# A change to a kernel

A Trainium2 kernel in Tile. Each change is traced through the code before it is run; then its result is given, and at the end why.

## The inputs

From the reference program:

~~~python
D_MODEL = 1024
BATCH = 1
SEQ = 512
DEPTH = 2
DEC_BATCH = 8
DEC_SEQ = 16
PAST_LEN = 512
CHUNK = 64
QBLOCK = 128
N_BRANCH = 4
BRANCH_W = D_MODEL // N_BRANCH
CONV_W = BRANCH_W
CONV_K = 3
DIFF_HEADS = 4
DIFF_DH = BRANCH_W // (2 * DIFF_HEADS)
DIFF_VD = 2 * DIFF_DH
DIFF_QK = DIFF_HEADS * 2 * DIFF_DH
DIFF_V = DIFF_HEADS * DIFF_VD
FOX_HEADS = 4
FOX_DH = BRANCH_W // FOX_HEADS
FOX_QKV = FOX_HEADS * FOX_DH
POOL_WINDOWS = (2, 4, 8, 16)
POOL_GROUPS = 4
POOL_W = BRANCH_W
POOL_GC = POOL_W // POOL_GROUPS
POOL_HIST = 15
D_FF = ((8 * D_MODEL + 3 * 256 - 1) // (3 * 256)) * 256
IN_SPLITS = (CONV_W, CONV_W, CONV_W, DIFF_QK, DIFF_QK, DIFF_V, FOX_QKV, FOX_QKV, FOX_QKV, FOX_HEADS, POOL_W)
N_IN = 3 * CONV_W + 2 * DIFF_QK + DIFF_V + 3 * FOX_QKV + FOX_HEADS + POOL_W
NEG_INF = -1e30
kernel_name = 'hybrid_streaming_encoder_step'
_drawn_inputs = setup_inputs
def setup_inputs(seed: int = 0) -> dict:
    key = jax.random.key(seed)
    ks = jax.random.split(key, 24)
    nrm = jax.random.normal
    f32 = jnp.float32
    return {
        'x_prompt': nrm(ks[0], (BATCH, SEQ, D_MODEL), f32),
        'x_sample': nrm(ks[1], (DEC_BATCH, DEC_SEQ, D_MODEL), f32),
        'cache_diff_k': nrm(ks[2], (DEPTH, DEC_BATCH, PAST_LEN, DIFF_HEADS, 2, DIFF_DH), f32),
        'cache_diff_v': nrm(ks[3], (DEPTH, DEC_BATCH, PAST_LEN, DIFF_HEADS, DIFF_VD), f32),
        'cache_fox_k': nrm(ks[4], (DEPTH, DEC_BATCH, PAST_LEN, FOX_HEADS, FOX_DH), f32),
        'cache_fox_v': nrm(ks[5], (DEPTH, DEC_BATCH, PAST_LEN, FOX_HEADS, FOX_DH), f32),
        'cache_fox_lf': jax.nn.log_sigmoid(3.0 + nrm(ks[6], (DEPTH, DEC_BATCH, PAST_LEN, FOX_HEADS), f32)),
        'state_conv': nrm(ks[7], (DEPTH, DEC_BATCH, CONV_K - 1, CONV_W), f32),
        'state_pool': nrm(ks[8], (DEPTH, DEC_BATCH, POOL_HIST, POOL_W), f32),
        'g_norm': 1.0 + 0.05 * nrm(ks[9], (DEPTH, 4, D_MODEL), f32),
        'w_in': nrm(ks[10], (DEPTH, D_MODEL, N_IN), f32) * D_MODEL ** -0.5,
        'b_forget': jnp.linspace(1.0, 4.0, FOX_HEADS, dtype=f32)[None] + 0.1 * nrm(ks[11], (DEPTH, FOX_HEADS), f32),
        'conv_w': nrm(ks[12], (DEPTH, CONV_K, CONV_W), f32) * CONV_K ** -0.5,
        'lambda_qk': 0.1 * nrm(ks[13], (DEPTH, 4, DIFF_DH), f32),
        'diff_subln': 1.0 + 0.05 * nrm(ks[14], (DEPTH, DIFF_VD), f32),
        'pool_w': nrm(ks[15], (DEPTH, POOL_GROUPS, POOL_GC, POOL_GC), f32) * POOL_GC ** -0.5,
        'pool_scale': 1.0 + 0.05 * nrm(ks[16], (DEPTH, POOL_W), f32),
        'w_branch': nrm(ks[17], (DEPTH, N_BRANCH, BRANCH_W, D_MODEL), f32) * BRANCH_W ** -0.5,
        'w_gate': nrm(ks[18], (DEPTH, N_BRANCH, D_MODEL, D_MODEL), f32) * D_MODEL ** -0.5,
        'b_gate': 0.01 * nrm(ks[19], (DEPTH, N_BRANCH, D_MODEL), f32),
        'w_out': nrm(ks[20], (DEPTH, D_MODEL, D_MODEL), f32) * D_MODEL ** -0.5,
        'w_ffn_in': nrm(ks[21], (DEPTH, D_MODEL, 2 * D_FF), f32) * D_MODEL ** -0.5,
        'w_ffn_out': nrm(ks[22], (DEPTH, D_FF, D_MODEL), f32) * D_FF ** -0.5,
    }
def setup_inputs(seed=0):
    import zlib
    import numpy as np
    out = dict(_drawn_inputs(seed))
    spreads = {}
    factors = {'lambda_qk': 2.732, 'b_gate': 8.0}
    for name, (base, spread) in spreads.items():
        noise = np.random.default_rng([zlib.crc32(name.encode()), seed]).standard_normal(out[name].shape)
        drawn = base * np.exp(spread * noise) if base else spread * noise
        out[name] = __import__('jax').numpy.asarray(drawn.astype(out[name].dtype))
    for name, factor in factors.items():
        out[name] = (out[name] * factor).astype(out[name].dtype)
    return out
~~~

## The kernel

This version passes the check below. Parts that the changes do not touch are left out, as marked.

~~~python
import math
from collections import deque
from contextlib import ExitStack
import concourse.bass as bass
import concourse.tile as tile
from concourse import mybir
from concourse._compat import with_exitstack
F32 = mybir.dt.float32
F32R = mybir.dt.float32r
AF = mybir.ActivationFunctionType
ALU = mybir.AluOpType
AX = mybir.AxisListType
L = 2
D = 1024
T = 640
TP = 512
NS = 8
TD = 16
PAST = 512
KEYS = PAST + TD
DFF = 2816
NJ = DFF // 128
HT = T // 2
CUT = 384
NEG = -1e30
BIG = 3.0e38
NSLOT = 33
ORDER = [0, 1, 2, 3, "v", 4, 5, 6, 7, 9, 10, 8, 11, 12, 13, 14, 15]
PACE = [2.2] * 16 + [1.8] * 16 + [1.8] + [3.6] * 8 + [5] * 9
# ... lines 30 to 35 stand in the diff
C_D = C_ID + 128
C_DD = C_D + 512
C_CM = C_DD + KEYS
C_R = C_CM + 384
C_BD = C_R + 64
C_BF = C_BD + 16
C_QS = C_BF + 8
C_IW = C_QS + 2
C_IV = C_IW + 2
C_CV = C_IV + 32
C_SL = C_CV + 2
C_END = C_SL + 2
M_BG, M_CW, M_PS, M_SL, M_BFG, M_LQ, M_END = 0, 32, 38, 40, 104, 108, 236
@with_exitstack
def encoder_step(ctx: ExitStack, tc: tile.TileContext, I, O):
    nc = tc.nc
    V, A, G, PE, SP = nc.vector, nc.scalar, nc.gpsimd, nc.tensor, nc.sync
    cpool = ctx.enter_context(tc.tile_pool(name="const", bufs=1))
    hpool = ctx.enter_context(tc.tile_pool(name="big", bufs=1))
    spool = ctx.enter_context(tc.tile_pool(name="slots", bufs=1))
    wpool = ctx.enter_context(tc.tile_pool(name="weights", bufs=2))
# ... lines 57 to 69 left out
    def alloc(dt=F32):
        i = free_slots.pop(0)
        low[0] = min(low[0], len(free_slots))
        t = spool.tile([128, T], dt, tag=f"s{i}", name=nm("s"))
        slot_of[id(t)] = (i, t)
        return t
    def free(*ts):
        for t in ts:
            i, _ = slot_of.pop(id(t))
            free_slots.append(i)
    def stat(n, tag):
        return tpool.tile([128, n], F32, tag=tag, name=nm(tag))
    def psD():
        return psd.tile([128, 2, 512], F32, tag="D", name=nm("D"))
    def psS():
        return pss.tile([128, 512], F32, tag="S", name=nm("S"))
    def psT():
        return pst.tile([128, 512], F32, tag="T", name=nm("T"))
    def psO():
        return pso.tile([128, 512], F32, tag="O", name=nm("O"))
    def f32(ap):
        return ap.bitcast(F32)
    def copy(out, in_, scale=1.0):
        A.activation(out=out, in_=in_, func=AF.Copy, scale=scale)
    def sub(out, a, b):
        V.tensor_tensor(out=out, in0=a, in1=b, op=ALU.subtract)
    def split(hi, lo, src, scale=None):
        if scale is None:
            copy(hi, src)
            sub(lo, src, f32(hi))
        else:
            copy(hi, src, scale)
            V.scalar_tensor_tensor(out=lo, in0=src, scalar=scale, in1=f32(hi), op0=ALU.mult, op1=ALU.subtract)
    late = deque()
    credit = [0.0]
    def defer(fn, cost):
        late.append((fn, cost))
    def drain(budget):
        credit[0] = min(credit[0] + budget, budget)
        while late and credit[0] > 0.0:
            fn, cost = late.popleft()
            credit[0] -= cost
            fn()
    def defer_split(hi, lo, src, done=None):
        def low():
            sub(lo, src, f32(hi))
            if done:
                done()
        defer(lambda: copy(hi, src), 0.4)
# ... lines 119 to 121 left out
    def after(delay, fn):
        uid[0] += 1
        timers.append((now[0] + delay, uid[0], fn))
        timers.sort(key=lambda x: x[:2])
# ... lines 126 to 129 left out
    def step_late():
        if late:
            late.popleft()[0]()
        elif timers:
# ... lines 134 to 138 left out
    def need(cond):
        while not cond():
            assert step_late()
    cst = I["consts"]
    def const(name, off, n, rows=128):
        t = cpool.tile([128, n], F32, tag=name, name=name)
        SP.dma_start(out=t[:rows], in_=cst[:rows, off:off + n])
        return t
    def late_consts():
        s = alloc()
        SP.dma_start(out=s[:, :384], in_=cst[:, C_CM:C_CM + 384])
        def fin():
            copy(cm, s[:, :384])
            copy(identr, ident)
            free(s)
        after(4.0, fin)
    xs = [dpool.tile([5, 128, D], F32, tag=f"xs{i}", name=f"xs{i}") for i in range(3)]
    xsrc = [I["x"], xs[0], xs[1], xs[2]]
    fsc = dpool.tile([4, T], F32, tag="fsc", name="fsc")
    chunks = []
    for l in range(L):
        for c in ORDER:
            if c == "v":
                chunks += [((k, l, i), I["w_v"][l, g, i], 1032, "n") for g, k in enumerate(("vd", "vf")) for i in range(2)]
# ... lines 163 to 168 stand in the diff
                        chunks.append((("g", l, ph, b, f), I["w_gate"][l, min(ph, 1), b, f], 1024, "n"))
                    if b == bs[0] and f > 0:
                        n = 256 * len(bs)
                        chunks.append((("b", l, ph, f - 1), I["w_branch"][l, min(ph, 1), f - 1, :, 256 * bs[0]:256 * bs[0] + n], n, "n"))
        for h, c in ((0, 0), (0, 1), (1, 0), (0, 2), (1, 1), (1, 2), (0, 3), (1, 3)):
            chunks.append((("o", l, h, c), I["w_out"][l, h, c], 1024, "nx"[h]))
        for j in range(NJ):
            if j < J0 or j % 2 == 0:
# ... lines 177 to 183 stand in the diff
            chunks.append((("fo", l, 1, c), I["w_fo"][l, 1, c], 1024, "x" if c >= 7 else "n"))
# ... lines 185 to 195 stand in the diff
    lpos = {i: n for n, i in enumerate(loads)}
    raw_t, hl_t = {}, {}
    ptr = {"dma": 0, "split": 0}
    ext = {}
    def w_dma(upto):
        while ptr["dma"] <= min(upto, len(loads) - 1):
            i = loads[ptr["dma"]]
            _, src, n, _ = chunks[i]
            t = wpool.tile([128, 1032], F32, tag="raw", name=nm("raw"))
            SP.dma_start(out=t[:, :n], in_=src)
            raw_t[i] = t
            ptr["dma"] += 1
    def w_done(i):
        raw_t.pop(i)
        w_dma(lpos[i] + 2)
    low_part = []
    def flush(E=V):
        while low_part:
            lo, raw, hi, done = low_part.pop(0)
            E.tensor_tensor(out=lo, in0=raw, in1=hi, op=ALU.subtract)
            if done:
                done()
    def w_split(upto):
        while ptr["split"] <= min(upto, len(subs) - 1):
# ... lines 220 to 227 stand in the diff
                w_dma(lpos[i])
                src = raw_t[i][:, off:off + n]
                done = (lambda i=i: w_done(i)) if end else None
            if kind == "x":
                ext[key[0]](key, raw_t[i])
                flush()
                w_done(i)
            else:
                hi = wpool.tile([128, 516], F32R, tag="whi", bufs=4, name=nm("whi"))
                lo = wpool.tile([128, 516], F32R, tag="wlo", bufs=4, name=nm("wlo"))
                copy(hi[:, :n], src)
                low_part.append((lo[:, :n], src, f32(hi[:, :n]), done))
                hl_t[j] = (hi, lo)
            ptr["split"] += 1
    def w_ahead(key, p, n=2):
        j = sidx[key, p]
        while n > 0 and j + 1 < len(subs):
            j += 1
            if subs[j][5] != "x":
                n -= 1
        w_split(j)
    def w_sub(key, p=0, ahead=2):
        j = sidx[key, p]
        w_split(j)
        flush()
        w = hl_t.pop(j)
        if ahead:
            w_ahead(key, p, ahead)
        return w
    gbc = I["g_norm"]
    def load_g(l, i):
        ts = []
        for h in range(2):
            t = alloc()
            SP.dma_start(out=t[:, :512], in_=gbc[l, i, h * 512:(h + 1) * 512].partition_broadcast(128))
            ts.append(t)
        return ts
    def load_x(src, t):
        ts = []
        for h in range(2):
            s = alloc()
            SP.dma_start(out=s[:, :512], in_=src[t, :, h * 512:(h + 1) * 512])
            ts.append(s)
        return ts
    def rstd_of(ssum, n, out):
        G.tensor_tensor(out=out, in0=ssum, in1=mhalf[:, :n], op=ALU.pow)
    def norm1(xh, gs):
        st = stat(2, "st")
        jk = alloc()
        for h in range(2):
            A.activation(out=jk[:, :512], in_=xh[h][:, :512], func=AF.Square, scale=1.0 / 32.0, accum_out=st[:, h:h + 1])
        free(jk)
        ms = stat(1, "ms")
        V.tensor_scalar(out=ms, in0=st[:, 0:1], scalar1=st[:, 1:2], scalar2=EPS, op0=ALU.add, op1=ALU.add)
# ... lines 282 to 284 left out
        for h in range(2):
            s = alloc()
            V.scalar_tensor_tensor(out=s[:, :512], in0=xh[h][:, :512], scalar=r, in1=gs[h][:, :512], op0=ALU.mult, op1=ALU.mult)
# ... lines 288 to 300 left out
    def dense_k(Dt, w, kk, x, k, halves, start, stop, cut=HT):
        whv, wlv = (t[:, kk * 128:(kk + 1) * 128] for t in w)
        xh, xl = x
        for pi, (a, b) in enumerate(((whv, xh), (whv, xl), (wlv, xh))):
            for h in halves:
                c0, c1 = (0, cut) if h == 0 else (cut, T)
                PE.matmul(Dt[:, h, :c1 - c0], a, b[:, k, c0:c1], start=(start and pi == 0), stop=(stop and pi == 2))
# ... lines 308 to 312 left out
    def dense_steps(Dt, key, x):
        for k in range(8):
            if k % 4 == 0:
                w = w_sub(key, k // 4)
            dense_k(Dt, w, k % 4, x, k, (0, 1), k == 0, k == 7)
            if k < 7:
                yield 0.5
    def ab_start(keys, x, hooks, evac_fn):
        w = []
        Ds = [psD(), psD()]
        for i in range(2):
            w.append([w_sub(keys[i], p, 0) for p in range(2)])
            if i == 0:
                w_split(sidx[keys[1], 1])
# ... lines 327 to 334 left out
    def v2(t):
        return t.rearrange("p (a b) -> p a b", a=2)
# ... lines 337 to 339 left out
    x_first = [load_x(I["x"], t) for t in range(2)]
# ... lines 341 to 343 left out
    G.memset(mhalf, -0.5)
    one1 = cpool.tile([128, 1], F32, tag="one1", name="one1")
    G.memset(one1, 1.0)
    x_first.append(load_x(I["x"], 2))
    def vtile(i):
        return hpool.tile([128, 512], F32, tag=f"V{i}", name=nm("V"))
    w_dma(0)
    x_first.append(load_x(I["x"], 3))
    w_dma(1)
    x_first.append(load_x(I["x"], 4))
    tabD = const("tabD", C_D, 512)
    tabDD = const("tabDD", C_DD, KEYS)
    identr = cpool.tile([128, 128], F32R, tag="identr", name="identr")
    cm = cpool.tile([128, 384], F32R, tag="cm", name="cm")
    summ = const("summ", C_R, 64)
    sm = const("small", C_BD, C_END - C_BD)
    def smv(off, n):
# ... lines 361 to 366 stand in the diff
            return stat(c, "m"), stat(c, "nm"), stat(c, "z"), stat(c, "rz")
        def blocks(ps, p, nb):
            for j in range(nb):
                PE.transpose(ps[:, j * 128:(j + 1) * 128], p[:, j * 128:(j + 1) * 128], ident)
        def finish_tok(o, kidx, t):
            ps = psT()
            for c in range(2):
                PE.transpose(ps[:, c * 128:(c + 1) * 128], o[:, c * 128:(c + 1) * 128], ident)
            pv = ps[:, :256].rearrange("p (c n) -> p c n", c=2)
            split(S.Ohi[:, kidx:kidx + 2, t * 128:(t + 1) * 128], S.Olo[:, kidx:kidx + 2, t * 128:(t + 1) * 128], pv)
        def diff_norm(o, n, t0, rows=128):
            g = n // 64
            box = {}
            ov = o[:rows, :n].rearrange("p (h e) -> p h e", h=g)
            def one():
                sq = alloc()
                V.tensor_tensor(out=sq[:rows, :n], in0=o[:rows, :n], in1=o[:rows, :n], op=ALU.mult)
                s4 = stat(g, "s4")
                V.tensor_reduce(out=s4[:rows], in_=sq[:rows, :n].rearrange("p (h e) -> p h e", h=g), axis=AX.X, op=ALU.add)
                free(sq)
                m4 = stat(g, "m4")
                V.tensor_scalar(out=m4[:rows], in0=s4[:rows], scalar1=1.0 / 64.0, scalar2=EPS, op0=ALU.mult, op1=ALU.add)
                r4 = stat(g, "r4")
                G.tensor_tensor(out=r4[:rows], in0=m4[:rows], in1=mhalf[:rows, :g], op=ALU.pow)
# ... lines 391 to 394 left out
            after(t0, one)
            after(t0 + 1.5, two)
        def ready(kidx):
            S.ready[kidx] = S.ready.get(kidx, 0) + 1
        def finish_prompt(kidx, norm):
# ... lines 400 to 412 left out
            for t in range(4):
                after(t0 + 0.75 * t, lambda t=t: turned(t))
        class Unit:
            def load(u):
                pass
            def prep(u):
                pass
            def fin(u):
                pass
            def soft(u):
                pass
# ... lines 424 to 427 left out
        class DiffPrompt(Unit):
            def __init__(u, i, h):
                u.i, u.h = i, h
            def scores(u):
# ... lines 432 to 443 left out
                for c in range(2):
                    V.tensor_tensor_reduce(out=u.p[c][:, :nk], in0=pss_[c][:, :nk], in1=tabD[:, 512 - nk:512], op0=ALU.add, op1=ALU.max,
                                           scale=1.0, scalar=-BIG, accum_out=m[:, c:c + 1])
# ... lines 447 to 489 left out
        class FoxPrompt(Unit):
# ... lines 491 to 497 left out
            def scores(u):
# ... lines 499 to 501 left out
                m, nmx, _, _ = softmax_stats(1)
# ... lines 503 to 505 left out
                lo = n - 256
# ... lines 507 to 510 left out
                V.tensor_tensor_reduce(out=u.p[:, :nk], in0=ps[:, :nk], in1=S.nfk[h][:, :nk], op0=ALU.add, op1=ALU.max,
                                       scale=1.0, scalar=-BIG, accum_out=m)
# ... lines 513 to 560 left out
        def prep_k(kraw, ksmp, b):
            out = []
            for f in range(2):
                raw, hi, lo = kraw[f], alloc(F32R), alloc(F32R)
# ... lines 565 to 571 left out
        def split_v(vs):
            out = []
            for t in vs:
                hi, lo = alloc(F32R), alloc(F32R)
# ... lines 576 to 654 left out
        class DiffDecode(Decode):
# ... lines 656 to 668 left out
            def scores(u):
                pss_ = [psS(), psS()]
                for f in range(2):
                    hi, lo = u.kk[f]
# ... lines 673 to 750 left out
        def put(n, piece, fn, first=False):
# ... lines 752 to 783 left out
    def layer(l, Htag, Otag, hT, first_units):
        S = Layer()
        S.late = None
        S.pd = {}
        last = l == L - 1
        sml = cpool.tile([128, M_END], F32, tag="sml", name=nm("sml"))
        SP.dma_start(out=sml, in_=I["small"][l])
        hist = alloc()
        SP.dma_start(out=hist[:, :272], in_=I["hist"][l])
        lam_init = 0.8 - 0.6 * math.exp(-0.3 * l)
        S.Ohi, S.Olo = big(Otag + "h"), big(Otag + "l")
        hi, lo = hT
        Vt = [vtile(t) for t in range(5)]
        S.V = Vt
        lfx = cpool.tile([128, 5, 4], F32, tag="lfx", name=nm("lfx"))
        hb = cpool.tile([128, 32], F32, tag="hb", name=nm("hb"))
        S.hb = hb
        S.sml = sml
# ... lines 802 to 830 left out
        def ev_ac(Dt, f):
# ... lines 832 to 840 left out
            part = {}
# ... lines 842 to 846 left out
            def add(i):
                o = 2 - i
                w = part[i]
                G.tensor_tensor(out=y[:, o:640], in0=y[:, o:640], in1=w[:, o:640], op=ALU.add)
                free(w)
# ... lines 852 to 868 left out
        def ev_pu(Dt, f):
# ... lines 870 to 885 left out
            def double():
                cur, w = st["cur"], st["w"]
                dst = st["spare"] or pair()
# ... lines 889 to 913 left out
            def parts(i):
# ... lines 915 to 933 left out
        def pool_mm(f):
            dh, dl = S.pd.pop(f)
            wh, wl = S.pw[:, f * 128:(f + 1) * 128], S.pw[:, 256 + f * 128:256 + (f + 1) * 128]
            for h in range(2):
# ... lines 938 to 940 left out
                split(S.Ohi[:, 6 + f, h * HT:(h + 1) * HT], S.Olo[:, 6 + f, h * HT:(h + 1) * HT], ps[:, :HT],
                      scale=sml[:, M_PS + f:M_PS + f + 1])
# ... lines 943 to 953 left out
        def ev_qk(Dt, f, kind):
            raw = alloc()
            scale = 1.0
            if kind[1] == "q":
                scale = smv(C_QS + f, 1) if kind == "dq" else 0.125
# ... lines 959 to 962 left out
            dst = S.__dict__.setdefault(kind, {})
# ... lines 964 to 973 left out
            def stack(key, rows, n, last):
                t = alloc(F32R)
                for i, (which, r) in enumerate(rows):
                    src = f32(hl[which][r:r + n, :512])
# ... lines 978 to 1000 left out
        def evac_in(c, Dt):
            if c in evac:
                fn, f = evac[c]
                fn(Dt, f)
            else:
                kind = {1: "dq", 2: "dk", 6: "fq", 7: "fk"}[c // 2]
                ev_qk(Dt, c % 2, kind)
        def v_unit(key, grp):
            o, tt, d0, d1 = psO(), psT(), psD(), psD()
            acc = [o[:, :258], tt[:, :258], d0[:, 0, :258], d1[:, 0, :258], d1[:, 1, :258]]
            for c in range(4):
                wh, wl = (w.rearrange("p (k n) -> p k n", k=2) for w in w_sub((key, l, c // 2), c % 2))
                for kk in range(2):
                    k = 2 * c + kk
                    for t in range(5):
                        xh, xl = hi[:, k, t * 128:(t + 1) * 128], lo[:, k, t * 128:(t + 1) * 128]
# ... lines 1017 to 1020 left out
            for t in range(5):
# ... lines 1022 to 1024 left out
                dst = O["dv" if grp == 0 else "fv"][l, t * 128:(t + 1) * 128]
                after(1.0 + t, lambda t=t, dst=dst: SP.dma_start(out=dst, in_=Vt[t][:, 256 * grp:256 * grp + 256]))
            yield
        def forget():
# ... lines 1029 to 1031 left out
            a, e, s, s2, p = (w[:, i * n:(i + 1) * n] for i in range(5))
# ... lines 1033 to 1059 left out
        def foxd_setup():
# ... lines 1061 to 1073 left out
            def parts():
# ... lines 1075 to 1092 left out
        S.foxd_setup = foxd_setup
        S.fsc = fsc
        S.nfk = {}
        def unit_in(c):
            Dt = psD()
            yield from dense_steps(Dt, ("in", l, c), hT)
            evac_in(c, Dt)
            yield
        def p0():
# ... lines 1102 to 1104 left out
            for c in ORDER[2:7]:
                if c == "v":
                    yield from v_unit("vd", 0)
                    yield from v_unit("vf", 1)
                    forget()
                else:
                    yield from unit_in(c)
        def p1a():
            for c in ORDER[7:]:
                yield from unit_in(c)
                if c == ORDER[7]:
                    S.vslot, S.vslot2 = alloc(F32R), alloc(F32R)
                    split(S.vslot[:, :512], S.vslot2[:, :512], Vt[4])
# ... lines 1118 to 1120 left out
        S.merged = []
        S.ready = {}
        S.att = None
        def demand(kidx):
            while S.ready.get(kidx, 0) < 2:
                if S.ready.get(kidx, 0) < 2 and not step_late():
                    next(S.att)
        def gates(ph):
            bs = PHASES[ph]
            brs = [(0, 3, 1, 2)[2 * min(ph, 1) + b] for b in bs]
            def branch(f, tg):
                wb = [w[:, :256 * len(bs)].rearrange("p (b k c) -> p b k c", k=2, c=128) for w in w_sub(("b", l, ph, f))]
                for b, br in enumerate(brs):
                    if br in (1, 2):
                        demand(2 * br)
                    Dt = psD()
                    c = 0
                    for k in range(2):
                        for w, x in ((wb[0], S.Ohi), (wb[0], S.Olo), (wb[1], S.Ohi)):
                            for h in range(2):
                                PE.matmul(Dt[:, h, :HT], w[:, b, k, :], x[:, 2 * br + k, h * HT:(h + 1) * HT], start=(c == 0), stop=(c == 5))
                            c += 1
                    flush()
                    V.scalar_tensor_tensor(out=v2(tg[b]), in0=v2(tg[b]), scalar=1.0, in1=Dt[:, :, :HT], op0=ALU.add, op1=ALU.mult)
                def gather():
                    acc = mp.get(f)
                    for t in tg:
                        if acc is None:
                            acc = mp[f] = t
                        else:
                            V.tensor_tensor(out=acc, in0=acc, in1=t, op=ALU.add)
                            free(t)
                def emit():
                    mh, ml = alloc(F32R), alloc(F32R)
                    split(mh, ml, mp[f], scale=0.5)
                    free(mp.pop(f))
                    S.merged.append((mh, ml))
# ... lines 1158 to 1163 stand in the diff
                for b, br in zip(bs, brs):
                    Dt = psD()
                    yield from dense_steps(Dt, ("g", l, ph, b, f), hT)
                    t = alloc()
                    A.activation(out=v2(t), in_=Dt[:, :, :HT], func=AF.Tanh, scale=0.5, bias=hb[:, 8 * br + f:8 * br + f + 1])
                    tg.append(t)
                    yield
# ... lines 1171 to 1180 stand in the diff
                w = w or 0.5
                flush()
                tick(w)
                drain((1.3 if S.att is None else 0.8) * w)
                cr += w
                while S.att is not None and cr > 0.0:
                    c = next(S.att, None)
                    if c is None:
                        S.att = None
                    else:
                        cr -= c
        first_units(evac_in)
        drive(p0())
        S.att = attention(l, S)
# ... lines 1195 to 1201 stand in the diff
            def accs(h):
                a, b = psD(), psD()
                return [psO(), psT(), b[:, 0, :], a[:, 0, :], (a, b)[h][:, 1, :]]
            def mm(ps, t, k, w, first, last):
                ah, al = lhs(k, t)
                wh, wl = w
                for pi, (a, b) in enumerate(((ah, wh), (ah, wl), (al, wh))):
                    PE.matmul(ps, a, b, start=(first and pi == 0), stop=(last and pi == 2))
            gs = load_g(l, gi)
            acc = accs(0)
            for n, k in enumerate(order):
                ahead(n)
                w = w_sub((key, l, 0, k // 2), k % 2)
# ... lines 1215 to 1219 left out
            for t in range(5):
                V.tensor_tensor(out=mix[t], in0=acc[t], in1=gs[0][:, :512], op=ALU.mult)
                A.activation(out=jk[:, :512], in_=acc[t], func=AF.Square, scale=1.0 / 32.0, accum_out=st0[:, t:t + 1])
            free(jk, gs[0])
            acc = accs(1)
            for c in h1_chunks:
                for kk in range(2):
                    w = w_sub((key, l, 1, c), kk)
                    for t in range(5):
                        mm(acc[t], t, 2 * c + kk, [v[:, :512] for v in w], c == 0 and kk == 0, False)
                    rel(key, 2 * c + kk)
            nx = nxt["first"]
            if nx:
                w_split(sidx[nx[0], 1])
# ... lines 1234 to 1238 left out
            def scaled(t):
                s1 = stat(1, "s1")
                jk, y = alloc(), alloc()
                A.activation(out=jk[:, :512], in_=acc[t], func=AF.Square, scale=1.0 / 32.0, accum_out=s1)
                V.tensor_tensor(out=y[:, :512], in0=acc[t], in1=gs[1][:, :512], op=ALU.mult)
                free(jk)
                ms = stat(1, "ms")
                V.tensor_scalar(out=ms, in0=s1, scalar1=st0[:, t:t + 1], scalar2=EPS, op0=ALU.add, op1=ALU.add)
# ... lines 1247 to 1249 left out
            def update(t):
                x = xt[t]
                y, r = ys.pop(t)
                for h, m in enumerate((mix[t], y[:, :512])):
# ... lines 1254 to 1280 left out
            free(gs[1])
# ... lines 1282 to 1284 left out
            def start(evac_fn):
# ... lines 1286 to 1288 left out
                ab_start(nx, (nxt["hi"], nxt["lo"]), ({2: mid}, {6: lambda: turned(4)}), evac_fn)
# ... lines 1290 to 1292 left out
        def rel(key, k):
            for t in rel_map.pop((key, k), ()):
# ... lines 1295 to 1299 left out
        S.win = {}
        def ext_o(key, raw):
            c = key[3]
            split(whh[:, 2 * c:2 * c + 2, 0:512], whl[:, 2 * c:2 * c + 2, 0:512], raw[:, :1024].rearrange("p (k n) -> p k n", k=2))
            for k in (2 * c, 2 * c + 1):
                S.win[k] = (whh[:, k, 0:512], whl[:, k, 0:512])
        ext["o"] = ext_o
        h2 = (big(Otag + "h"), big(Otag + "l"))
        def lhs_o(k, t):
            return tuple(m[:, t * 128:(t + 1) * 128] for m in S.merged[k])
        start = mix_phase(8, lhs_o, "o", range(8), (), range(8), 1, xsrc[2 * l], xsrc[2 * l + 1],
                          {"first": (("fi", l, 0, 0), ("fi", l, 0, 1)), "g": (l, 2), "hi": h2[0], "lo": h2[1]}, lambda n: need(lambda: len(S.merged) > n))
# ... lines 1312 to 1314 left out
        def ev_fi(j, g, Dt):
            if j == 0:
                views = lambda s: [(s[:, :CUT], Dt[:, 0, :CUT]), (s[:, CUT:], Dt[:, 1, :T - CUT])]
            else:
                views = lambda s: [(v2(s), Dt[:, :, :HT])]
            if g == 0:
                acts[j] = alloc()
                for a, ps in views(acts[j]):
                    A.activation(out=a, in_=ps, func=AF.Silu)
            else:
                for a, ps in views(acts[j]):
                    V.tensor_tensor(out=a, in0=ps, in1=a, op=ALU.mult)
        blk = {}
        def load_blocks(j):
            if j < NJ and j % 2:
                blk[j] = [vtile(q) for q in range(4)]
                for q in range(4):
                    SP.dma_start(out=blk[j][q], in_=I["w_fi"][l, j, q // 2, :, 512 * (q % 2):512 * (q % 2) + 512])
        def blocks_of(j):
            if j % 2 == 0 and j not in blk:
# ... lines 1335 to 1407 stand in the diff
                for w in dense_steps(Dt, ("fi", l, j, g), h2):
# ... lines 1409 to 1423 stand in the diff
            xh, xl = moving[p]
            for k in range(4):
                a, b = wh[:, k * 128:(k + 1) * 128], wl[:, k * 128:(k + 1) * 128]
                for pi, (w, x) in enumerate(((a, xh), (a, xl), (b, xh))):
                    PE.matmul(ps[:, :HT], w, x[k], start=(k == 0 and pi == 0), stop=(k == 3 and pi == 2))
                if k == 1:
                    flush()
                    tick(1.0)
            return ps[:, :HT]
        def strassen(j):
            act, X, Y = alloc(), alloc(), alloc()
            acts[j] = act
            s1, u2, u3, c22 = X[:, :HT], X[:, HT:], Y[:, :HT], Y[:, HT:]
            def add(out, a, b, op=ALU.add):
                V.tensor_tensor(out=out, in0=a, in1=b, op=op)
            p1 = product(psO(), j, 0)
            for fn in tail[:1]:
                fn()
            copy(s1, p1)
            p6 = product(psS(), j, 1)
            for fn in tail[1:]:
                fn()
            tail.clear()
# ... lines 1447 to 1453 stand in the diff
            p2 = product(psD()[:, 0, :], j, 4)
            add(s1, p2, s1)
            A.activation(out=act[:, :HT], in_=s1, func=AF.Silu)
            p4 = product(psD()[:, 0, :], j, 5)
            add(s1, u3, p4, ALU.subtract)
            add(act[:, :HT], act[:, :HT], s1, ALU.mult)
            p3 = product(psS(), j, 6)
            add(u2, p3, u2)
            def gate():
                A.activation(out=act[:, HT:], in_=u2, func=AF.Silu)
            def last():
                V.tensor_tensor(out=act[:, HT:], in0=act[:, HT:], in1=c22, op=ALU.mult)
                free(X, Y)
            tail.extend((gate, last))
        for j in range(J0, NJ):
            strassen(j)
        pair = {}
        def convert(n):
            if n >= NJ:
# ... lines 1473 to 1482 left out
            split(*pair[k], acts[k])
# ... lines 1484 to 1486 left out
        for fn in tail:
            fn()
        S.win = {}
        def ext_fo(key, raw):
            c = key[3]
            for kk in range(2):
                k = 2 * c + kk
                wh, wl = alloc(F32R), alloc(F32R)
                split(wh[:, :512], wl[:, :512], raw[:, kk * 512:(kk + 1) * 512])
                S.win[k] = (wh[:, :512], wl[:, :512])
                rel_map[("w", k)] = (wh, wl)
        ext["fo"] = ext_fo
        def lhs_f(k, t):
            return tuple(m[:, t * 128:(t + 1) * 128] for m in pair[k])
        if last:
            nxt = {"first": None, "g": None}
        else:
            nh = (big(Otag + "h"), big(Otag + "l"))
            nxt = {"first": (("in", l + 1, 0), ("in", l + 1, 1)), "g": (l + 1, 0), "hi": nh[0], "lo": nh[1]}
# ... lines 1506 to 1508 left out
    with tc.manual_schedule():
        h0 = (big("Ph"), big("Pl"))
        def first(evac_fn):
# ... lines 1512 to 1531 left out
def _constants():
# ... lines 1533 to 1539 left out
    row = np.arange(128)
# ... lines 1541 to 1561 left out
    selb = np.zeros((80, 8, 128), np.float32)
    bias = np.zeros((16, KEYS), np.float32)
# ... lines 1564 to 1570 left out
def _pack(a):
    import numpy as np
    A = np.ascontiguousarray
# ... lines 1574 to 1598 left out
    fi = a["w_ffn_in"].reshape(L, 8, 128, 2, NJ, 128)
# ... lines 1600 to 1666 left out
~~~

## The check

Each version is built for the chip and then run in the instruction-level simulator with its race detector on. The run must end, and the outputs must be finite and agree with the reference within bounds. A version can fail by a data race, a semaphore race, a deadlock, NaN or inf, wrong values, a read of memory that it has not written, or a refusal by the build. The simulator fills memory that was never written with NaN and refuses most reads of bytes that still belong to an earlier tile. Tile gives a tile its slot at its first write; tiles of one tag take their slots in the order in which the code first writes them, while other ready work may be reordered; a deadlock over slots is found when the kernel is built.

## Change 1, to the kernel above

~~~diff
--- before.py
+++ after.py
@@ -30,6 +30,7 @@
 START = 5.0
 PHASES = ((0, 1), (0,), (1,))
 J0 = 3
+GATE_F = 5
 FO_ORDER = (4, 0, 1, 2, 3, 5, 6, 7, 8, 9, 10)
 EPS = 1e-6
 C_ID = 0
@@ -163,6 +164,14 @@
             else:
                 chunks.append((("in", l, c), I["w_in"][l, c], 1024, "n"))
         for ph, bs in enumerate(PHASES):
+            if ph == 2:
+                for p in range(5):
+                    for part, f in (((0,), 2 * p - 2), ((1, 2), 2 * p - 1), ((3, 4, 5, 6), -1)):
+                        if p < 4:
+                            chunks.append((("gs", l, p), None, part, "s"))
+                        if f >= 0:
+                            chunks.append((("b", l, 2, f), I["w_branch"][l, 1, f, :, 256:512], 256, "n"))
+                continue
             for f in range(9):
                 for b in bs if f < 8 else bs[:1]:
                     if f < 8:
@@ -177,7 +186,7 @@
                 for g in range(2):
                     chunks.append((("fi", l, j, g), I["w_fi"][l, j, g], 1024, "n" if j < J0 else "r"))
             if j >= J0:
-                chunks.append((("fs", l, j), None, 0, "s"))
+                chunks.append((("fs", l, j), None, range(7), "s"))
         for c in FO_ORDER:
             chunks.append((("fo", l, 0, c), I["w_fo"][l, 0, c], 1024, "n"))
         for c in (0, 1, 2, 3, 7, 4, 8, 5, 9, 6, 10):
@@ -185,11 +194,15 @@
     index = {c[0]: i for i, c in enumerate(chunks)}
     subs, sidx, loads = [], {}, []
     for i, (key, _, n, kind) in enumerate(chunks):
-        parts = 7 if kind == "s" else 2 if kind == "n" and n > 512 else 1
-        if kind != "s":
-            loads.append(i)
+        if kind == "s":
+            for p in n:
+                sidx[key, p] = len(subs)
+                subs.append((key, p, i, 0, 512, kind, False))
+            continue
+        loads.append(i)
         if kind == "r":
             continue
+        parts = 2 if kind == "n" and n > 512 else 1
         for p in range(parts):
             sidx[key, p] = len(subs)
             subs.append((key, p, i, p * (n // parts), n // parts, kind, p == parts - 1))
@@ -220,8 +233,7 @@
             j = ptr["split"]
             key, p, i, off, n, kind, end = subs[j]
             if kind == "s":
-                src, done = ext["fs"](key, p)
-                n = 512
+                src, done = ext[key[0]](key, p)
             else:
                 if i not in raw_t and lpos[i] >= ptr["dma"]:
                     flush()
@@ -361,6 +373,59 @@
         return sm[:, off - C_BD:off - C_BD + n]
     class Layer:
         pass
+    wsum = {}
+    def weight_sums(key, blocks):
+        a11, a12, a21, a22 = blocks
+        s1, s2, s3, s4 = (alloc() for _ in range(4))
+        for o, x, y, op in ((s1, a21, a22, ALU.add), (s2, s1[:, :512], a11, ALU.subtract), (s3, a11, a21, ALU.subtract),
+                            (s4, a12, s2[:, :512], ALU.subtract)):
+            G.tensor_tensor(out=o[:, :512], in0=x, in1=y, op=op)
+        wsum[key] = (s1, s2, s3, s4)
+    def product_weights(key, p, blocks, freed):
+        if p in (0, 4, 5):
+            return blocks()[{0: 0, 4: 1, 5: 3}[p]], freed if p == 5 else None
+        src = wsum[key][{1: 1, 2: 2, 3: 0, 6: 3}[p]]
+        return src[:, :512], lambda: free(src)
+    def quadrant(h, r, c):
+        return [[x[:, 4 * r + k, c * HT:(c + 1) * HT] for k in range(4)] for x in h]
+    def token_sums(h, dst, at, step=0.6):
+        hv = [f32(x) for x in h]
+        def quad(x, r, c, q):
+            return hv[x][:, 4 * r + 2 * q:4 * r + 2 * q + 2, c * HT:(c + 1) * HT]
+        def chain(E, out, first, terms, q):
+            o = v2(out)
+            for n, (x, r, c, op) in enumerate(terms):
+                a = o if n else quad(0, *first, q) if isinstance(first, tuple) else v2(first)
+                E.tensor_tensor(out=o, in0=a, in1=quad(x, r, c, q), op=op)
+        t = {}
+        P_, M_ = ALU.add, ALU.subtract
+        def form(q):
+            t[q] = [alloc() for _ in range(4)]
+            chain(V, t[q][0], (0, 1), ((0, 0, 0, M_), (1, 0, 1, P_), (1, 0, 0, M_)), q)
+            chain(G, t[q][2], (1, 1), ((0, 0, 1, M_), (1, 1, 1, P_), (1, 0, 1, M_)), q)
+        def form2(q):
+            o = v2(t[q][1])
+            V.tensor_tensor(out=o, in0=quad(0, 1, 1, q), in1=v2(t[q][0]), op=M_)
+            V.tensor_tensor(out=o, in0=o, in1=quad(1, 1, 1, q), op=P_)
+        def form4(q):
+            chain(V, t[q][3], t[q][1], ((0, 1, 0, M_), (1, 1, 0, M_)), q)
+        def hi(i, q):
+            copy(dst(i, q)[0], t[q][i])
+        def lo(i, q):
+            d = dst(i, q)
+            sub(d[1], t[q][i], f32(d[0]))
+            free(t[q][i])
+        for q in range(2):
+            for fn in (form, form2, form4):
+                after(at, lambda fn=fn, q=q: fn(q))
+                at += 2.5 * step
+        for q in range(2):
+            for i in (0, 1, 3, 2):
+                if dst(i, q):
+                    after(at, lambda i=i, q=q: hi(i, q))
+                    after(at + step, lambda i=i, q=q: lo(i, q))
+                    at += step
+        return t
     def attention(l, S):
         slopes = [2.0 ** (-8.0 * (h + 1.0) / 4) for h in range(4)]
         def softmax_stats(c):
@@ -1158,6 +1223,9 @@
                 defer(gather, 0.75)
                 if ph == len(PHASES) - 1:
                     defer(emit, 0.75)
+            if ph == 2:
+                yield from strassen_gates(brs[0], branch)
+                return
             pend = None
             for f in range(8):
                 tg = []
@@ -1171,10 +1239,121 @@
                     if b == bs[0] and f > 0:
                         branch(f - 1, pend)
                         yield
+                if ph == 1:
+                    prepare_gates(f)
                 pend = tg
             branch(7, pend)
-            if ph < len(PHASES) - 1:
+            yield
+        gq = {}
+        def load_gates(p):
+            if p < 4:
+                t = [alloc() if p % 2 else vtile(q) for q in range(4)]
+                gq["blk", p] = t
+                for q in range(4):
+                    SP.dma_start(out=t[q][:, :512], in_=I["w_gate"][l, 1, 1, 2 * p + q // 2, :, 512 * (q % 2):512 * (q % 2) + 512])
+        def gate_sums(p):
+            if p < 4:
+                weight_sums(("gs", l, p), [t[:, :512] for t in gq["blk", p]])
+        def ext_gs(key, p):
+            n = key[2]
+            t = gq["blk", n]
+            def done():
+                if n % 2:
+                    free(*t)
+                load_gates(n + 2)
+            return product_weights(key, p, lambda: [x[:, :512] for x in t], done)
+        ext["gs"] = ext_gs
+        def prepare_gates(f):
+            if f == 2:
+                load_gates(0)
+            elif f == GATE_F:
+                gq["t2"] = [(alloc(F32R), alloc(F32R)) for q in range(2)]
+                row = {0: 0, 1: 6}
+                gq["t"] = token_sums(hT, lambda i, q: None if i == 3 else gq["t2"][q] if i == 2 else [x[:, row[i] + q, :] for x in (S.Ohi, S.Olo)], 1.0)
+            elif f == 7:
+                gate_sums(0)
+                for k in range(4):
+                    src = v2(gq["t"][k // 2][3])[:, k % 2]
+                    split(hi[:, k, HT:], lo[:, k, HT:], src)
+                free(*[gq["t"][q][3] for q in range(2)])
+        def strassen_gates(br, branch):
+            def t_op(i):
+                if i == 3:
+                    return quadrant(hT, 0, 1)
+                if i == 2:
+                    return [[gq["t2"][k // 2][x][:, (k % 2) * HT:(k % 2 + 1) * HT] for k in range(4)] for x in range(2)]
+                r = 0 if i == 0 else 6
+                return [[x[:, r + k // 2, (k % 2) * HT:(k % 2 + 1) * HT] for k in range(4)] for x in (S.Ohi, S.Olo)]
+            moving = [quadrant(hT, 0, 0), t_op(1), t_op(2), t_op(0), quadrant(hT, 1, 0), t_op(3), quadrant(hT, 1, 1)]
+            out = {}
+            def product(ps, n, p):
+                wh, wl = w_sub(("gs", l, n), p)
+                xh, xl = moving[p]
+                for k in range(4):
+                    a, b = wh[:, k * 128:(k + 1) * 128], wl[:, k * 128:(k + 1) * 128]
+                    for pi, (w, x) in enumerate(((a, xh), (a, xl), (b, xh))):
+                        PE.matmul(ps[:, :HT], w, x[k], start=(k == 0 and pi == 0), stop=(k == 3 and pi == 2))
+                    if k == 1:
+                        yield
+                out["p"] = ps[:, :HT]
+            def add(o, a, b, op=ALU.add):
+                V.tensor_tensor(out=o, in0=a, in1=b, op=op)
+            def tanh(t, half, src, f):
+                A.activation(out=t[:, half * HT:(half + 1) * HT], in_=src, func=AF.Tanh, scale=0.5, bias=hb[:, 8 * br + f:8 * br + f + 1])
+            for _ in S.att or ():
+                pass
+            S.att = None
+            free(S.nfd, *S.selb, S.vslot, S.vslot2)
+            load_gates(1)
+            tail = []
+            pend = []
+            for n in range(4):
+                f = 2 * n
+                ta, tb, X, Y = alloc(), alloc(), alloc(), alloc()
+                s1, u2, u3, c22 = X[:, :HT], X[:, HT:], Y[:, :HT], Y[:, HT:]
+                yield from product(psO(), n, 0)
+                copy(s1, out["p"])
+                for fn in tail:
+                    fn()
                 yield
+                if pend:
+                    branch(f - 2, [pend[0]])
+                    yield
+                yield from product(psS(), n, 1)
+                add(u2, out["p"], s1)
+                yield
+                yield from product(psS(), n, 2)
+                add(u3, out["p"], u2)
+                yield
+                if pend:
+                    branch(f - 1, [pend[1]])
+                    yield
+                yield from product(psT(), n, 3)
+                add(c22, out["p"], u3)
+                add(u2, out["p"], u2)
+                tanh(tb, 1, c22, f + 1)
+                gate_sums(n + 1)
+                yield
+                yield from product(psD()[:, 0, :], n, 4)
+                add(s1, out["p"], s1)
+                tanh(ta, 0, s1, f)
+                yield
+                yield from product(psD()[:, 0, :], n, 5)
+                add(s1, u3, out["p"], ALU.subtract)
+                tanh(tb, 0, s1, f + 1)
+                yield
+                yield from product(psS(), n, 6)
+                add(u2, out["p"], u2)
+                def end(ta=ta, u2=u2, f=f, X=X, Y=Y):
+                    tanh(ta, 1, u2, f)
+                    free(X, Y)
+                tail = [end]
+                pend = [ta, tb]
+                yield
+            tail[0]()
+            branch(6, pend[:1])
+            branch(7, pend[1:])
+            free(*[t for p in gq["t2"] for t in p])
         def drive(gen):
             cr = 0.0
             for w in gen:
@@ -1195,7 +1374,6 @@
         drive(p1a())
         for ph in range(len(PHASES)):
             drive(gates(ph))
-        free(S.nfd, *S.selb, S.vslot, S.vslot2)
         def mix_phase(nk, lhs, key, order, h1_chunks, win, gi, xin, xout, nxt, ahead):
             mix = [vtile(t) for t in range(5)]
             st0 = tpool.tile([128, 5], F32, tag="st0", bufs=2, name=nm("st0"))
@@ -1335,73 +1513,24 @@
                 t = [raw_t[index["fi", l, j, g]] for g in range(2)]
                 blk[j] = [t[q // 2][:, 512 * (q % 2):512 * (q % 2) + 512] for q in range(4)]
             return blk[j]
-        wsum = {}
-        def weight_sums(j):
-            if j >= NJ:
-                return
-            a11, a12, a21, a22 = blocks_of(j)
-            s1, s2, s3, s4 = (alloc() for _ in range(4))
-            for o, x, y, op in ((s1, a21, a22, ALU.add), (s2, s1[:, :512], a11, ALU.subtract), (s3, a11, a21, ALU.subtract),
-                                (s4, a12, s2[:, :512], ALU.subtract)):
-                G.tensor_tensor(out=o[:, :512], in0=x, in1=y, op=op)
-            wsum[j] = (s1, s2, s3, s4)
+        def sums(j):
+            if j < NJ:
+                weight_sums(("fs", l, j), blocks_of(j))
         def ext_fs(key, p):
             j = key[2]
-            s1, s2, s3, s4 = wsum[j]
-            src = blocks_of(j)[{0: 0, 4: 1, 5: 3}[p]] if p in (0, 4, 5) else (s2, s3, s1, s4)[{1: 0, 2: 1, 3: 2, 6: 3}[p]]
-            done = None
-            if p in (1, 2, 3, 6):
-                done = lambda: free(src)
-            elif p == 5:
-                def done():
-                    del blk[j]
-                    if j % 2:
-                        load_blocks(j + 2)
-                    else:
-                        for g in range(2):
-                            w_done(index["fi", l, j, g])
-            return src[:, :512], done
+            def done():
+                del blk[j]
+                if j % 2:
+                    load_blocks(j + 2)
+                else:
+                    for g in range(2):
+                        w_done(index["fi", l, j, g])
+            return product_weights(key, p, lambda: blocks_of(j), done)
         ext["fs"] = ext_fs
         tq = (big(Htag + "h"), big(Htag + "l"))
-        hv = [f32(x) for x in h2]
-        def token_sums():
-            def quad(x, r, c, q):
-                return hv[x][:, 4 * r + 2 * q:4 * r + 2 * q + 2, c * HT:(c + 1) * HT]
-            def chain(E, dst, first, terms, q):
-                o = v2(dst)
-                for n, (x, r, c, op) in enumerate(terms):
-                    E.tensor_tensor(out=o, in0=quad(0, *first, q) if n == 0 and isinstance(first, tuple) else (v2(first) if n == 0 else o),
-                                    in1=quad(x, r, c, q), op=op)
-            t = {}
-            P_, M_ = ALU.add, ALU.subtract
-            def form(q):
-                t[q] = [alloc() for _ in range(4)]
-                chain(V, t[q][0], (0, 1), ((0, 0, 0, M_), (1, 0, 1, P_), (1, 0, 0, M_)), q)
-                chain(G, t[q][2], (1, 1), ((0, 0, 1, M_), (1, 1, 1, P_), (1, 0, 1, M_)), q)
-            def form2(q):
-                o = v2(t[q][1])
-                V.tensor_tensor(out=o, in0=quad(0, 1, 1, q), in1=v2(t[q][0]), op=M_)
-                V.tensor_tensor(out=o, in0=o, in1=quad(1, 1, 1, q), op=P_)
-            def form4(q):
-                chain(V, t[q][3], t[q][1], ((0, 1, 0, M_), (1, 1, 0, M_)), q)
-            def hi(i, q):
-                copy(tq[0][:, 2 * i + q, :], t[q][i])
-            def lo(i, q):
-                sub(tq[1][:, 2 * i + q, :], t[q][i], f32(tq[0][:, 2 * i + q, :]))
-                free(t[q][i])
-            at = 0.0
-            for q in range(2):
-                for fn in (form, form2, form4):
-                    after(at, lambda fn=fn, q=q: fn(q))
-                    at += 1.5
-            for q in range(2):
-                for i in (0, 1, 3, 2):
-                    after(at, lambda i=i, q=q: hi(i, q))
-                    after(at + 0.6, lambda i=i, q=q: lo(i, q))
-                    at += 0.6
         load_blocks(J0)
         start(lambda i, Dt: ev_fi(0, i, Dt))
-        token_sums()
+        token_sums(h2, lambda i, q: [x[:, 2 * i + q, :] for x in tq], 0.0)
         for j in range(1, J0):
             for g in range(2):
                 Dt = psD()
@@ -1409,15 +1538,13 @@
                     flush()
                     tick(w)
                 if j == J0 - 1 and g == 0:
-                    weight_sums(J0)
+                    sums(J0)
                 ev_fi(j, g, Dt)
                 tick(0.5)
         need(lambda: not timers)
-        def h2_op(r, c):
-            return [[x[:, 4 * r + k, c * HT:(c + 1) * HT] for k in range(4)] for x in h2]
         def t_op(i):
             return [[x[:, 2 * i + k // 2, (k % 2) * HT:(k % 2 + 1) * HT] for k in range(4)] for x in tq]
-        moving = [h2_op(0, 0), t_op(1), t_op(2), t_op(0), h2_op(1, 0), t_op(3), h2_op(1, 1)]
+        moving = [quadrant(h2, 0, 0), t_op(1), t_op(2), t_op(0), quadrant(h2, 1, 0), t_op(3), quadrant(h2, 1, 1)]
         tail = []
         def product(ps, j, p):
             wh, wl = w_sub(("fs", l, j), p)
@@ -1447,7 +1574,7 @@
             add(u2, p6, s1)
             p7 = product(psS(), j, 2)
             add(u3, p7, u2)
-            weight_sums(j + 1)
+            sums(j + 1)
             p5 = product(psT(), j, 3)
             add(c22, p5, u3)
             add(u2, p5, u2)
~~~

### Trace

1. The diff, hunk by hunk.
 - New constant `GATE_F = 5`.
 - Chunk list: phase 2 becomes `("gs", l, p)` entries of kind "s", with parts (0), (1,2), (3..6), interleaved with `("b", l, 2, f)`.
 - `("fs", l, j)` now carries `range(7)`. The subs builder expands kind "s" from `n`, and `w_split` calls `ext[key[0]]`.
 - New shared helpers: `weight_sums`, `product_weights`, `quadrant`, `token_sums` (slots `s0..s32`, GpSimd, VectorE and ScalarE).
 - `gates`: phase 2 goes to `strassen_gates`, and phase 1 calls `prepare_gates(f)`.
 - `load_gates` uses tags V0..V3 or four slots. `prepare_gates` writes the `t2` slots, rows 0, 1, 6, 7 of `S.Ohi`/`S.Olo`, and `hi`/`lo[:, 0:4, HT:]`.
 - `free(S.nfd, *S.selb, ...)` moves before the phase 2 products.
 - The FFN part uses the shared helpers.

2. Chunk order. For p=0 the subs are gs0 part 0, parts 1,2, then 3..6, with no "b", since f is -2, -1, -1. For p=1: gs1 part 0, b0, parts 1,2, b1, parts 3..6. For p=4 only b6 and b7 remain. `strassen_gates` consumes product 0, `branch(f - 2)`, products 1 and 2, `branch(f - 1)`, products 3..6. At n=1 that is b0 and b1, and after the loop b6 and b7. The orders agree.

3. Does lookahead reach "gs" too early? In phase 1 at f=7, `branch(6)` takes b6 and splits two ahead: b7 and gs0 part 0. Part 0 needs only `gq["blk", 0]`, loaded at f=2. `branch(7)` then reaches gs0 part 1, which needs `wsum`. `gate_sums(0)` ran in `prepare_gates(7)` just before. Closed.

4. Algebra. `weight_sums` gives s1=a21+a22, s2=s1-a11, s3=a11-a21, s4=a12-s2. `{1: 1, 2: 2, 3: 0, 6: 3}` picks s2, s3, s1, s4, as the old table did. The moving list is B11, T2, T3, T1, B21, T4, B22. C11=P1+P2 goes to `ta` half 0, C21=u3-P4 to `tb` half 0, C22 to `tb` half 1, and C12 to `ta` half 1. The formulas hold provided every T operand is present when read.

5. FFN side. `token_sums(h2, ..., 0.0)` keeps spacing 1.5 and 0.6, and `need(lambda: not timers)` stands before its products. `product_weights` evaluates `blocks()` before `done` can delete `blk[j]`. Closed. The same question for the gates: what makes the timers finish before the products?

6. Timers in the gate path. `prepare_gates(5)` runs at time T and calls `token_sums(hT, ..., 1.0)`, so `at` starts at 1.0 with `step` 0.6. Forms run at T+1.0, 2.5, 4.0 (q=0) and 5.5, 7.0, 8.5 (q=1). After six steps `at` is 10.0. Then, skipping i=3, whose `dst` is None:
 - q=0: i=0 hi 10.0, lo 10.6; i=1 hi 10.6, lo 11.2; i=2 hi 11.2, lo 11.8.
 - q=1: i=0 hi 11.8, lo 12.4; i=1 hi 12.4, lo 13.0; i=2 hi 13.0, lo 13.6.

7. The clock of `drive`. Each yield is worth 0.5 (`w = w or 0.5`), passed to `tick(w)`. One f of phase 1 has 7 yields in `dense_steps`, one after `tg.append(t)` and one after `branch`: 4.5. So `prepare_gates(7)` runs at T+9.0. The forms are done (last at 8.5), so `gq["t"][1][3]` exists, and overwriting quadrant (0,1) follows its last form read at 7.0 and the last full gate product. That use is sound. `branch(7, pend)` and its yield bring T+9.5.

8. Phase 2, n=0. It resumes at T+9.5. Product 0 uses B11 and yields once inside (T+10.0); `copy(s1, out["p"])` and `yield` give T+10.5. `pend` is empty, so no `branch` and no `demand` runs. Product 1 issues k=0,1 at T+10.5 with rows `S.Ohi[:, 6]` and `S.Olo[:, 6]`. Their writers are due at 10.6 and 11.2. These rows still hold the pool branch: finite but wrong. At T+11.0 k=2,3 read row 7, due at 12.4 and 13.0.

9. Product 2. After product 1 the yield gives T+11.5. `t_op(2)` takes `gq["t2"][k // 2][x]`. At T+11.5 `t2[0][0]` has been written (11.2), but `t2[0][1]` is due at 11.8. The second pass `(a, xl)` of k=0 therefore reads a tile that no instruction has written. At T+12.0 k=2 reads `t2[1][0]`, due at 13.0. `t2` comes from `alloc(F32R)` in `prepare_gates(5)`, and nothing else writes it. Tile cannot mend this: it orders a read after writes already traced, and here the write is traced later.

10. Could something pull the timers forward? `step_late` does so, called by `need` and `demand`. `demand(2)` in phase 1 acts only while the diff result is unready, and `demand(4)` first runs in `branch` at n=1. `for _ in S.att or (): pass` contains no tick in printed lines. The bodies of `tick` and part of `attention` are left out. If the remaining attention called `need` until the timers were empty, the fault would vanish; no printed line shows that.

11. V tags. `load_gates(0)` at phase 1 f=2 opens new V0..V3. Prompt attention reads the old values. `p1a` (10 units of 4.0), phase 0 (68) and three gates come to about 121 units, whereas the first 32 `PACE` entries sum to 64, so the prompt units should be over. Exact reads are left out.

12. Slots near f=7: 8 `mp`, 2 gate tiles, 4 `t2`, 8 sums, 4 `wsum` and about 5 attention tiles make about 31 of `NSLOT = 33`. This is tight, and the total cannot be formed exactly. The early `free` follows the drained generator, and freed slots join the end of the list, so immediate reuse is unlikely.

13. `load_gates(n + 2)` is called from `done` at part 5, after `flush` has emitted the last subtraction of A22; A11 and A12 were split earlier, and A21 is read only in `gate_sums`. S4 was formed from A12 in `gate_sums`. Closed.

14. Weighing. Stale rows 6 and 7 would give wrong values only at the final comparison. The read of `t2[0][1]` before its first write comes later in the code, but stops the build or simulator before any comparison. It follows from printed time counts of 11.5 against 11.8, whatever the engine schedule. Slot exhaustion and an unseen early drain are the remaining doubts. The forecast is a read of never-written memory.

Verdict before the run: it reads memory that it has not written, or goes out of bounds (chance of passing: 22 in 100).

### Result

The version read memory that it had not written, or went out of bounds.

~~~text
RuntimeError: Attempt to read data for sbuf tensor s1306_5906 (id: 986) accessed memory that's potentially conflicting with
  - s1266_5715 (line 74, id: 952)
~~~

## Trying a fix

Step 9 found it: product 2 reads `gq["t2"]` before its timed copy. `s1306_5906` is likely that tile, still without a write, and `s1266_5715` the earlier tile in its slot. The products need an empty timer list first, which also mends step 8's rows.

~~~diff
--- before.py
+++ after.py
@@ -1304,4 +1304,5 @@
                 pass
             S.att = None
+            need(lambda: not timers)
             free(S.nfd, *S.selb, S.vslot, S.vslot2)
             load_gates(1)
~~~

All copies into `t2` and rows 0, 1, 6 and 7 are now traced before product 0, and six sum tiles return to the pool before `load_gates(1)` takes four. Attention is already drained, so its deferred work also ends before `free`. The remaining risks are a slot shortage inside a left-out timer and a second fault in the reuse of the V tiles or in the values, which the first error may have hidden. Chance of passing: 77 in 100.

The patched version passed the check.

The pass confirms that the products lacked a wait; it does not prove the tile guessed as likely, and the patched version was not run on a chip. The patch cures the fault. It also forces all queued late work and unrelated timers, and gives up spreading the token copies over the early products. Product 0 reads none of them, so by the printed lines the wait could stand just before product 1 (not run).

## Why change 1 failed

The rule comes from the message and the stated check: a tile owns its slot only from its first write. Tile orders a read only after writes already traced. Before the change, `need(lambda: not timers)` in the FFN, the only user of `token_sums`, gave this protection.

By the code a chip would be harmed too: the matmuls would take stale slot bytes, and product 1 stale `S.Ohi` and `S.Olo` rows (not run).

The trace in hindsight. Step 9 decided it, resting on the counts of steps 6 to 8; these recount correctly, 11.5 against 11.8. Step 7 is false in "last form read at 7.0": `form2(1)` at 7.0 reads quadrant (1,1), and quadrant (0,1) is last read by `form(1)` at T+5.5. Its conclusion stands. The stale rows 6 and 7 of step 8 are a second fault; the patched version lacks it, because an empty timer list covers those writes as well. The result bears out the doubt's answer in step 10: no unseen early drain rescued the read. Slot exhaustion (step 12) did not come first, and the patched version passed with the same allocations, six sum tiles being freed sooner. Steps 7 to 9 take it that `tick(w)` moves the clock by `w`, and the patch that `step_late` runs the due timer; both bodies are left out. Steps 10 to 12 leaned on left-out attention lines, and step 12 on an estimate. Its remark that immediate reuse of the freed slots is unlikely does not follow from that estimate: with about 31 of 33 slots in use, `load_gates(1)` and the first four tiles of the loop take eight slots right after the `free`.

To carry over. When a helper whose writes are queued on timers gains a second caller, check that each queued write is traced before the first read of what it writes, by a wait or, where no wait stands, by a count of the ticks between them.
